# A change to a kernel

A Trainium2 kernel in Tile. Each change is traced through the code before it is run; then its result is given, and at the end why.

## The inputs

From the reference program:

~~~python
D_MODEL = 1024
BATCH = 1
SEQ = 512
DEPTH = 2
N_Q_HEADS = 8
N_KV_HEADS = 2
HEAD_DIM = 64
Q_GROUP = N_Q_HEADS // N_KV_HEADS
WINDOW = 128
BLOCK = 128
ROPE_THETA = 500000.0
ROT_DIM = HEAD_DIM // 4
ATTN_WIDTH = N_Q_HEADS * HEAD_DIM
KV_WIDTH = N_KV_HEADS * HEAD_DIM
NEG_INF = -1e30
CONV_WIDTH = D_MODEL // 2
CONV_K = 3
SSM_WIDTH = D_MODEL // 2
SSM_GROUP = 16
SSM_GROUPS = SSM_WIDTH // SSM_GROUP
SSM_STATE = 64
DT_MIN = 1e-3
DT_MAX = 1e-1
N_BRANCH = 3
GATE_WIDTH = N_BRANCH * D_MODEL
FFN_HIDDEN = -(-8 * D_MODEL // (3 * 256)) * 256
NORM_EPS = 1e-6
IN_SIZES = (ATTN_WIDTH, KV_WIDTH, KV_WIDTH, CONV_WIDTH, CONV_WIDTH, CONV_WIDTH, SSM_WIDTH, GATE_WIDTH)
IN_COLS = sum(IN_SIZES)
IN_SPLITS = tuple(int(v) for v in np.cumsum(IN_SIZES)[:-1])
DEPTH_2 = 1
ROPE_THETA_2 = 10000.0
EPS = 1e-6
ATTN_SCALE = HEAD_DIM ** -0.5
Q_BLOCK = 128
DSA_HEADS = 8
DSA_Q_RANK = 256
DSA_KV_RANK = 128
IDX_HEADS = 8
IDX_DIM = 64
DSA_TOPK_MAX = 256
NSA_HEADS = 8
CMP_BLOCK = 32
def setup_inputs(seed=0):
    out = dict(first_inputs(seed))
    for name, value in second_inputs(seed + 1).items():
        if name != "x":
            out[name + "_2"] = value
    return out
def setup_inputs(seed=0):
    import zlib
    import numpy as np
    out = dict(_drawn_inputs(seed))
    spreads = {}
    factors = {'b_gate': 5.421,
     'attn_sinks': 5.668,
     'ssm_a_re': 8.0,
     'ssm_b_re': 3.407,
     'ssm_b_im': 3.439,
     'ssm_c_re': 3.399,
     'ssm_c_im': 3.379,
     'ssm_log_dt': 2.7,
     'norm1_g_2': 3.794,
     'dsa_cq_g_2': 5.085,
     'dsa_ckv_g_2': 8.0,
     'idx_k_ln_g_2': 5.493,
     'idx_k_ln_b_2': 6.147,
     'dsa_qn_g_2': 8.0,
     'dsa_kn_g_2': 8.0,
     'nsa_cmp_pe_2': 8.0,
     'nsa_qn_g_2': 8.0,
     'nsa_kn_g_2': 8.0,
     'norm2_g_2': 8.0,
     'mem_norm_g_2': 8.0,
     'xq_norm_g_2': 8.0,
     'xk_norm_g_2': 8.0,
     'norm3_g_2': 9.64}
    for name, (base, spread) in spreads.items():
        noise = np.random.default_rng([zlib.crc32(name.encode()), seed]).standard_normal(out[name].shape)
        drawn = base * np.exp(spread * noise) if base else spread * noise
        out[name] = __import__('jax').numpy.asarray(drawn.astype(out[name].dtype))
    for name, factor in factors.items():
        out[name] = (out[name] * factor).astype(out[name].dtype)
    return out
~~~

## The kernel

This version passes the check below. Parts that the changes do not touch are left out, as marked.

~~~python
import math
from collections import deque
from contextlib import ExitStack
import numpy as np
import concourse.bass as bass
import concourse.tile as tile
from concourse import mybir
from concourse._compat import with_exitstack
FT = mybir.dt.float32
FR = mybir.dt.float32r
BF = mybir.dt.bfloat16
I32 = mybir.dt.int32
# ... lines 13 to 15 left out
PSUM = bass.MemoryType.PSUM
# ... lines 17 to 81 left out
def _constants():
# ... lines 83 to 114 left out
    C = np.concatenate([cos[:16], cos[:16], cos[16:], cos[16:]])
    S = np.concatenate([-sin[:16], sin[:16], -sin[16:], sin[16:]])
# ... lines 117 to 124 left out
def _host_pack(x, ins):
# ... lines 126 to 128 left out
    part = np.array([p + 16 if (p % 32) < 16 else p - 16 for p in range(64)])
# ... lines 130 to 234 left out
        for j, (key, k, c) in enumerate(sp):
            out[i, :, j * 128:(j + 1) * 128] = mats[key][k * 128:(k + 1) * 128, c * 128:(c + 1) * 128]
    return out
class _Net:
# ... lines 239 to 247 left out
        self.ps = P("psum", bufs=1, space=PSUM)
# ... lines 249 to 258 left out
        self.ws = 0
# ... lines 260 to 270 left out
    def rel(self, *ss):
        for s in ss:
            if isinstance(s, (list, tuple)):
                self.rel(*s)
            else:
                (self.free_r if s.dtype == FR else self.free_f).append(s)
# ... lines 277 to 279 left out
    def sa(self, name="sa"):
        t = self.ps.tile([128, 512], FT, tag="sa", bufs=2, name=name)
        return t
    def sb(self, name="sb"):
        t = self.ps.tile([128, 512], FT, tag="sb", bufs=2, name=name)
        return t
    def small(self, n=8, dt=FT, tag="st", bufs=4):
        n8 = -(-n // 8) * 8
        t = self.sp.tile([128, n8], dt, tag=f"{tag}{n8}", bufs=bufs, name=tag)
        t = t[:, :n]
        return t
# ... lines 291 to 336 left out
    def tick(self):
        for s in list(self.sides):
            try:
                next(s)
            except StopIteration:
                self.sides.remove(s)
    def side(self, g):
        self.sides.append(g)
        return g
    def run(self, g):
        for _ in g:
            self.tick()
    def drain(self, *gs):
        while any(g in self.sides for g in gs):
            self.tick()
    def prod(self, key, K, ms, rhs, evac, outer=True, kk=None, N=512):
        nc = self.nc
        ks = list(range(K)) if kk is None else list(kk)
        ms = list(ms)
        seq = []
        if outer:
            f = ms[:4]
            seq += [(k, m) for k in ks for m in f]
            ms = ms[4:]
        seq += [(k, m) for m in ms for k in ks]
        ps = {}
        for c0 in range(0, len(seq), 8):
            ch = seq[c0:c0 + 8]
            h, l = self.wnext([(self._key(key, m), k, self._col(key, m)) for k, m in ch])
            for j, (k, m) in enumerate(ch):
                first, last = k == ks[0], k == ks[-1]
                if first:
                    ps[m] = self.mm()
                rh, rl = rhs[k]
                wh, wl = h[:, j * 128:(j + 1) * 128], l[:, j * 128:(j + 1) * 128]
                p = ps[m][:, :N]
                nc.tensor.matmul(p, wh, rh, start=first, stop=False)
                nc.tensor.matmul(p, wh, rl, start=False, stop=False)
                nc.tensor.matmul(p, wl, rh, start=False, stop=last)
                if last:
                    evac(m, ps.pop(m))
            yield
# ... lines 379 to 387 left out
        nc.scalar.activation(h, src, AF.Copy, scale=1.0 if g is None else g)
# ... lines 389 to 393 left out
    def v(self, name, i=0, n=1):
        s, _ = _vec_layout()[name]
# ... lines 396 to 399 left out
    def rsqrt(self, out, ps, n, scale, eps, p=128):
        nc = self.nc
        bufs = 2 if n <= 8 else 1
# ... lines 403 to 405 left out
        V = nc.vector
        V.tensor_scalar(a, ps, scale, eps, op0=OP.mult, op1=OP.add)
        V.tensor_scalar(ii, a.bitcast(I32), 1, None, op0=OP.logical_shift_right)
# ... lines 409 to 413 left out
    def few(self, out, lhs, rhs, start=True, stop=True):
        for c in range(0, 128, 32):
            self.nc.tensor.matmul(out[c:c + 32], lhs[:, c:c + 32], rhs, start=start, stop=stop,
                                  skip_group_check=True)
    def tok_sums(self, ps, src, nblk=4):
# ... lines 419 to 426 left out
        ps = self.sa("pt")
# ... lines 428 to 455 left out
        ps = self.sb("nsum")
# ... lines 457 to 462 left out
        ps = self.sb("nb")
# ... lines 464 to 466 left out
def _gen_mix(N, i, X, st, st2, tab=None):
# ... lines 468 to 472 left out
    RS = st["rs"]
    xg = st["xg"]
    V, A, PE = nc.vector, nc.scalar, nc.tensor
# ... lines 476 to 486 left out
    for _ in range(3):
        next(g)
        N.tick()
    N.drain(fin)
    N.run(g)
    C, S = N.slot(), N.slot()
# ... lines 493 to 498 left out
        V.tensor_tensor(r, ps, RS, op=OP.mult)
        V.stream_shuffle(s, r, swap)
        V.tensor_tensor(r, r, C, op=OP.mult)
        V.tensor_tensor(s, s, S, op=OP.mult)
        V.tensor_tensor(r, r, s, op=OP.add)
        N.rel(s)
        return r
    def ev_kv(m, ps):
        if m == 0:
            kv["k"] = rope(ps)
        elif m == 1:
            vc = N.slot()
# ... lines 511 to 525 left out
        V.tensor_tensor(t, ps, RS, op=OP.mult)
# ... lines 527 to 546 left out
    def branch(b, key, y, last=None):
        Y = y
        for m0 in range(0, 8, 2):
# ... lines 550 to 555 left out
            def ev_y(m, ps):
# ... lines 557 to 564 left out
                if last is not None and m >= 6:
                    last(m)
            yield from N.prod(("g%d" % b, i), 8, (m0, m0 + 1), xg, ev_g, outer=False)
            if last is not None and m0 == 6:
                N.rel(st["xg"])
                for m in range(6):
                    last(m)
            yield from N.prod((key, i), 4, (m0, m0 + 1), Y, ev_y, outer=False)
    N.run(branch(1, "co", yc))
    N.rel(yc)
    N.drain(att)
    N.run(branch(0, "ao", out["o"]))
    N.rel(out["o"])
    N.drain(ssm_side)
# ... lines 579 to 587 left out
    def ev_glu(m, ps):
        t = N.slot()
        A.activation(t, ps, AF.Tanh, scale=0.5)
        V.scalar_tensor_tensor(t, t, 1.0, ys[m], op0=OP.add, op1=OP.mult)
        h, l = N.rslot(), N.rslot()
        A.activation(h, t, AF.Copy, scale=0.5)
        V.scalar_tensor_tensor(l, t, 0.5, h.bitcast(FT), op0=OP.mult, op1=OP.subtract)
        yg[m] = (h, l)
        N.rel(t, ys[m])
    N.run(N.prod(("glu", i), 4, range(4), ysp, ev_glu))
# ... lines 598 to 602 left out
    N.run(branch(2, "so", yg, fin_m))
    N.rel(yg, RS)
    def ev_mix(m, ps):
        V.scalar_tensor_tensor(X[m], ps, 0.5, X[m], op0=OP.mult, op1=OP.add)
        N.norm_add(st2, m, X[m], N.v(f"norm_ffn{i}", m))
    N.run(N.prod(("mix", i), 8, range(8), mg, ev_mix))
    N.rel(mg)
def _gen_attn1(N, i, qT, kv, out):
    nc = N.nc
    V, A, PE = nc.vector, nc.scalar, nc.tensor
    yield
    ps = N.sa("vt")
    vt = N.slot()
    for b in range(4):
        PE.transpose(ps[:, b * 128:(b + 1) * 128], kv["vc"][:, b * 128:(b + 1) * 128], N.ident)
    A.activation(vt, ps, AF.Copy)
    N.rel(kv["vc"])
    k = kv["k"]
    yield
    out["o"] = [(N.rslot(), N.rslot()) for _ in range(4)]
    def probs(n, P):
        off = 128 if n == 0 else 0
        den = N.small(32, tag="dn", bufs=2)
        for u in range(2):
            pp = [N.mm("s1").rearrange("p (h k) -> p h k", h=2) for h in range(2)]
            for w in range(2):
                for h in range(2):
                    hs = slice(64 * h, 64 * h + 64)
                    PE.matmul(pp[h][:, w, off:], qT[2 * u + w][hs, n * 128:(n + 1) * 128],
                              k[hs, n * 128 - 128 + off:(n + 1) * 128], start=True, stop=True)
            for h, ps in enumerate(pp):
                j = 4 * h + 2 * u
                q = N.small(8, tag="at")
# ... lines 636 to 658 left out
    def values(n, P):
        o = N.sb("ot")
        T = {}
        bs = [1] if n == 0 else [0, 1]
        for s in range(len(bs) + 1):
            if s < len(bs):
                for h in range(2):
                    pt = N.sa("pt")
                    for t in range(4):
                        c = (t % 2) * 256 + bs[s] * 128
                        PE.transpose(pt[:, t * 128:(t + 1) * 128], P[t // 2, h][:, c:c + 128], N.ident)
                    T[s, h] = N.slot()
                    A.activation(T[s, h], pt, AF.Copy)
                if s == len(bs) - 1:
                    N.rel(list(P.values()))
            if s:
                for h in range(2):
                    v0 = (n - 1 + bs[s - 1]) * 128 + 64 * h
                    PE.matmul(o[64 * h:64 * h + 64], vt[:, v0:v0 + 64], T[s - 1, h], start=(s == 1),
# ... lines 678 to 682 left out
    for n in range(5):
        P = {}
        a = probs(n, P) if n < 4 else iter(())
        b = iter(()) if prev is None else values(n - 1, prev)
        while True:
            more = [next(g, 1) for g in (a, b)]
# ... lines 689 to 693 left out
def _ssm_tables(N, i):
    nc = N.nc
    V = nc.vector
# ... lines 697 to 704 left out
    def ts(a, s1, s2=None, op0=OP.mult, op1=None, out=None, dt=FT):
        o = new(dt) if out is None else out
        if s2 is None:
# ... lines 708 to 711 left out
    def tt(a, b, op, out=None):
        o = new() if out is None else out
        V.tensor_tensor(o, a, b, op=op)
        return o
    def stt(a, s, b, op0, op1, out=None):
        o = new() if out is None else out
        V.scalar_tensor_tensor(o, a, s, b, op0=op0, op1=op1)
# ... lines 719 to 731 left out
    def sincos(x):
# ... lines 733 to 737 left out
        r2 = tt(r, r, OP.mult)
        s = ts(r2, 2.755731922398589e-06)
        for k in (-1.984126984126984e-04, 8.333333333333333e-03, -1.6666666666666666e-01):
            stt(s, k, r2, OP.add, OP.mult, out=s)
        stt(s, 1.0, r, OP.add, OP.mult, out=s)
        c = ts(r2, -2.755731922398589e-07)
        for k in (2.48015873015873e-05, -1.388888888888889e-03, 4.1666666666666664e-02, -0.5):
            stt(c, k, r2, OP.add, OP.mult, out=c)
# ... lines 746 to 788 left out
        V.tensor_tensor(t1, xr, yr, op=OP.mult)
        V.tensor_tensor(t2, xi, yi, op=OP.mult)
        V.tensor_tensor(orr, t1, t2, op=OP.subtract)
        V.tensor_tensor(t1, xr, yi, op=OP.mult)
        V.tensor_tensor(t2, xi, yr, op=OP.mult)
        V.tensor_tensor(oi, t1, t2, op=OP.add)
# ... lines 795 to 803 left out
    nc.sync.dma_start(Br[:, :256], N.T["sb"][i, 0])
    nc.sync.dma_start(Bi[:, :256], N.T["sb"][i, 1])
# ... lines 806 to 814 left out
    for z, b in enumerate((BBr, BBi)):
        t = N.cp.tile([128, 16, 2, 16], FT, tag=f"bbz{z}", name="bbz")
        nc.gpsimd.memset(t, 0.0)
        for h in range(2):
            hs = slice(64 * h, 64 * h + 64)
            V.tensor_copy(t[hs, :, h], v3(b)[hs])
# ... lines 821 to 830 left out
    for _ in range(3):
# ... lines 832 to 859 left out
    N.ssm_t[i] = T
def _gen_ssm(N, i, Ud, Yd, Kd, out):
    nc = N.nc
    V, A, PE, G = nc.vector, nc.scalar, nc.tensor, nc.gpsimd
# ... lines 864 to 872 left out
    for r in range(4):
# ... lines 874 to 884 left out
        V.tensor_tensor(v4(Xr), pw(PWr, 1), b3(BBr), op=OP.mult)
        V.tensor_tensor(v4(t1), pw(PWi, 1), b3(BBi), op=OP.mult)
        V.tensor_tensor(Xr, Xr, t1, op=OP.subtract)
        V.tensor_tensor(v4(Xi), pw(PWr, 1), b3(BBi), op=OP.mult)
        V.tensor_tensor(v4(t1), pw(PWi, 1), b3(BBr), op=OP.mult)
        V.tensor_tensor(Xi, Xi, t1, op=OP.add)
        yield
        BL = []
        for X in (Xr, Xi):
            ps = N.sb("bl")
            for a in range(4):
                PE.transpose(ps[:, a * 128:(a + 1) * 128], X[:, a * 128:(a + 1) * 128], N.ident)
            b = N.slot()
            A.activation(b, ps, AF.Copy)
# ... lines 899 to 902 left out
        ps = N.sb("v")
        for a in range(4):
            for z in range(2):
                for h in range(2):
                    PE.matmul(ps[64 * h:64 * h + 64, z * 256 + a * 64:z * 256 + a * 64 + 64],
# ... lines 908 to 914 left out
        V.tensor_tensor(z2(ta), p2, wb(Wr), op=OP.mult)
        V.tensor_tensor(z2(tb), p2, wb(Wi), op=OP.mult)
# ... lines 917 to 923 left out
        V.tensor_tensor_scan(tb, rb, ta, 0.0, op0=OP.mult, op1=OP.add)
        V.tensor_tensor(z2(ta), z2(tb), wb(Wr), op=OP.mult)
        V.tensor_tensor(z2(rb), z2(tb), wb(Wi), op=OP.mult)
        av, bv = [q.rearrange("p (z a k) -> p z a k", z=2, a=4) for q in (ta, rb)]
        Ss = [N.slot(), N.slot()]
        for z in range(2):
            G.memset(Ss[z], 0.0)
            sv = Ss[z].rearrange("p (a h k) -> p a h k", a=4, h=2)
            for h in range(2):
                hs = slice(64 * h, 64 * h + 64)
                V.tensor_tensor(sv[hs, :, h, 1:], av[hs, z, :, :63], bv[hs, 1 - z, :, :63],
# ... lines 935 to 938 left out
        V.tensor_tensor(v4(CLr), pw(PWr, 0), c3(Cr), op=OP.mult)
        V.tensor_tensor(v4(t1), pw(PWi, 0), c3(Ci), op=OP.mult)
        V.tensor_tensor(CLr, CLr, t1, op=OP.subtract)
        V.tensor_tensor(v4(CLi), pw(PWr, 0), c3(Ci), op=OP.mult)
        V.tensor_tensor(v4(t1), pw(PWi, 0), c3(Cr), op=OP.mult)
# ... lines 944 to 948 left out
        ps = N.sb("k")
        for a in range(4):
            for z, CL in enumerate((CLr, CLi)):
                PE.matmul(ps[32 * a:32 * a + 32, :128], T["bz"][z][:, 4 * r + a].rearrange("p h c -> p (h c)"),
                          CL[:, a * 128:(a + 1) * 128], start=(z == 0), stop=(z == 1), skip_group_check=True)
        ks = N.slot()
        A.activation(ks[:, :128], ps[:, :128], AF.Copy)
# ... lines 956 to 966 left out
        ps = N.sb("y")
# ... lines 968 to 970 left out
        for a in range(4):
            c = slice(a * 128, (a + 1) * 128)
            for z, CL in enumerate((CLr, CLi)):
                PE.matmul(ps[:, c], CL[:, c], Ss[z][:, c], start=False, stop=(z == 1), skip_group_check=True)
        yt = N.slot()
        A.activation(yt, ps, AF.Copy)
# ... lines 977 to 988 left out
def _gen_ffn(N, i, X, st, st2, g_next, norm_add):
    nc = N.nc
    V, A = nc.vector, nc.scalar
    fin = N.side(N.norm_fin(st))
    next(fin)
    RS, xg = st["rs"], st["xg"]
    parts = [range(0, 8), range(8, 16), range(16, 22)]
    for p, js in enumerate(parts):
# ... lines 997 to 1011 left out
        g = N.prod(lambda k: ((("gt", "up")[k % 2], i), k // 2), 8, ks, xg, ev, outer=(p == 0))
        if p == 0:
            for _ in range(3):
                next(g)
                N.tick()
            N.drain(fin)
        N.run(g)
        if p == len(parts) - 1:
            N.rel(st["xg"], RS)
# ... lines 1021 to 1025 left out
        N.run(N.prod(("fo", i), None, range(8), R, ev_o, kk=js))
        N.rel([a[j] for j in js])
def _gen_att2(N, X, st, st2, gg, mem=None):
    nc = N.nc
    V, A, PE, G = nc.vector, nc.scalar, nc.tensor, nc.gpsimd
    xg = st["xg"]
    half2 = N.c("half2")
# ... lines 1033 to 1035 left out
    rcq, rkv, rki = rows[:, 12:16], rows[:, 16:20], rows[:, 20:24]
    r2 = rows[:, 24:32]
    S1 = N.slot()
# ... lines 1039 to 1041 left out
    def norms():
        yield
        ps = N.sb("nsum")
        for k, key in enumerate(("acc", "acc2")):
            N.tok_sums(lambda b: ps[:, 4 * k + b:4 * k + b + 1], st[key])
            N.rel(st[key])
        s2, r1 = N.small(4, tag="sq", bufs=2), N.small(4, tag="r1", bufs=2)
        N.rsqrt(rf, ps[:, 0:4], 4, 1.0 / D, EPS)
        V.tensor_tensor(s2, ps[:, 4:8], rf, op=OP.mult)
        V.tensor_tensor(s2, s2, rf, op=OP.mult)
        N.rsqrt(r1, s2, 4, 1.0 / D, EPS)
        V.tensor_tensor(s1, rf, r1, op=OP.mult)
        V.tensor_tensor(s1q, s1, s1, op=OP.mult)
        yield
        ps = N.sb("nb")
        N.bcast(lambda b: s1[:, b:b + 1].to_broadcast([128, 128]), S1, ps)
# ... lines 1058 to 1061 left out
    def residual():
# ... lines 1063 to 1065 left out
        ps = N.sb("nb")
# ... lines 1067 to 1073 left out
    C, S = N.slot(), N.slot()
    nc.sync.dma_start(C, N.T["rope"][2])
    nc.sync.dma_start(S, N.T["rope"][3])
    swap = [(p + 16) % 32 for p in range(32)]
    def rope(src, g=None):
        q, s = N.slot(), N.slot()
        V.stream_shuffle(s, src, swap)
        if g is None:
            V.tensor_tensor(q, src, C, op=OP.mult)
            V.tensor_tensor(s, s, S, op=OP.mult)
        else:
            V.scalar_tensor_tensor(q, src, N.v(g), C, op0=OP.mult, op1=OP.mult)
            V.scalar_tensor_tensor(s, s, N.v(g + "s"), S, op0=OP.mult, op1=OP.mult)
        V.tensor_tensor(q, q, s, op=OP.add)
        N.rel(s)
        return q
    def fetch(ps):
        q = N.slot()
        A.activation(q, ps, AF.Copy)
# ... lines 1093 to 1097 left out
    lat = {}
    def ev_lat(m, ps):
        if m == 3:
            lat["kx"] = N.slot()
            A.activation(lat["kx"][:96], ps[:96], AF.Copy)
        else:
            lat["sq", m] = square(ps)
            lat[m] = N.split(ps, N.v("cq_g", m) if m < 2 else N.v("ckv_g"))
    def latents():
        kx = lat["kx"]
        ps = N.sb("ls")
        for b in range(4):
            c = slice(b * 128, (b + 1) * 128)
            N.few(ps[:, b:b + 1], lat["sq", 0][:, c], ones1, stop=False)
            N.few(ps[:, b:b + 1], lat["sq", 1][:, c], ones1, start=False)
            N.few(ps[:, 4 + b:5 + b], lat["sq", 2][:, c], ones1)
        N.rel([lat["sq", m] for m in range(3)])
        kt = N.sb("kt")
        for b in range(4):
            PE.transpose(kt[:, b * 96:(b + 1) * 96], kx[:96, b * 128:(b + 1) * 128], N.ident[:96, :96])
# ... lines 1118 to 1122 left out
        m4, a = N.small(8, tag="mu", bufs=2), N.small(12, tag="la", bufs=2)
# ... lines 1124 to 1137 left out
        V.tensor_tensor(r2[:, 0:4], rcq, rcq, op=OP.mult)
        V.tensor_tensor(r2[:, 4:8], rkv, rkv, op=OP.mult)
        V.tensor_tensor(q.rearrange("p (b h c) -> p b h c", b=4, h=2),
                        dv[:, :, None, :].to_broadcast([128, 4, 2, 64]),
                        rki[:, :, None, None].to_broadcast([128, 4, 2, 64]), op=OP.mult)
        V.scalar_tensor_tensor(tk[:, :, 0:8], tk[:, :, 0:8], 512.0 ** -0.5, b4(rcq, 8), op0=OP.mult, op1=OP.mult)
        A.activation(tk[:, :, 8:32], tk[:, :, 8:32], AF.Tanh, scale=0.5)
        V.tensor_scalar(tk[:, :, 8:32], tk[:, :, 8:32], 1.0, 0.5, op0=OP.add, op1=OP.mult)
        lat["tok"] = tk
        yield
        ps = N.sb("kb")
        for b in range(4):
            PE.transpose(ps[:, b * 128:(b + 1) * 128], q[:, b * 128:(b + 1) * 128], N.ident)
        A.activation(d, ps, AF.Identity, bias=N.v("ln_b"), scale=N.v("ln_g"))
        N.rel(q)
        lat["ki"] = rope(d)
        N.rel(d)
    qn, qd, qi = [None] * 4, [None] * 4, [None] * 4
    rqn = N.keep([128, 4, 4, 2], FT, "rqn")
    rqd = N.keep([128, 4, 4, 2], FT, "rqd")
# ... lines 1158 to 1168 stand in the diff
        V.scalar_tensor_tensor(v(a), v(src), 1.0 / div, bc(rowq), op0=OP.mult, op1=OP.mult)
        N.rsqrt(out, a, n, 1.0, EPS)
        V.scalar_tensor_tensor(v(out), v(out), mul, bc(row), op0=OP.mult, op1=OP.mult)
    def ev_q(key, dst, rr, g, row, rowq):
        def ev(m, ps):
            x, sq = fetch(ps), square(ps)
            dst[m] = rope(x, g)
            N.rel(x)
            head_sums(key, m, sq)
            if m == 3:
                fold(rr.rearrange("p b t h -> p (b t h)"), hs_ps.pop(key)[:, :32], 32, 64, row, rowq, -0.125)
        return ev
    def ev_qi(m, ps):
        x = fetch(ps)
        qi[m] = rope(x)
        N.rel(x)
    kk, vt = {}, {}
    krow = N.keep([128, 16], FT, "krow")
    def ev_k(m, ps):
        x, sq = fetch(ps), square(ps)
        kk[m] = rope(x, ("nk1", "nk2")[m])
        N.rel(x)
        head_sums("k", m, sq, 2)
        if m == 1:
            N.side(k_norm())
    def k_norm():
        fold(krow, hs_ps.pop("k")[:, :16], 16, 64, s1, s1q, 1.0)
        yield
        for m in range(2):
            ps = N.sb("kb")
            rv = krow.rearrange("p (b k h) -> p b k h", k=2, h=2)
            for b in range(4):
                for h in range(2):
                    PE.matmul(ps[64 * h:64 * h + 64, b * 128:(b + 1) * 128],
# ... lines 1203 to 1206 left out
    def values():
        ps = [N.mm("vv"), N.mm("vv")]
        for c in range(2):
            h, l = N.wnext([((nm, 2), k, 0) for k in range(4 * c, 4 * c + 4) for nm in ("vs", "vw")])
            for j in range(4):
                k = 4 * c + j
                wh, wl = h[:, j * 256:(j + 1) * 256], l[:, j * 256:(j + 1) * 256]
                for b in range(4):
                    xh, xl = [q[:, b * 128:(b + 1) * 128] for q in xg[k]]
                    p = ps[b // 2][:, (b % 2) * 256:(b % 2) * 256 + 256]
                    first = k == 0 and b % 2 == 0
                    PE.matmul(p, xh, wh, start=first, stop=False, skip_group_check=True)
                    PE.matmul(p, xl, wh, start=False, stop=False, skip_group_check=True)
                    PE.matmul(p, xh, wl, start=False, stop=(k == 7), skip_group_check=True)
# ... lines 1221 to 1226 left out
    def latent_kv():
        h, l = N.wnext([(("ukv", 2), 0, 0)])
        ch, cl = lat[2]
        ps = N.mm("uk")
        for b in range(4):
            c = slice(b * 128, (b + 1) * 128)
            PE.matmul(ps[:, c], ch[:, c], h[:, :128], start=True, stop=False, skip_group_check=True)
            PE.matmul(ps[:, c], cl[:, c], h[:, :128], start=False, stop=False, skip_group_check=True)
            PE.matmul(ps[:, c], ch[:, c], l[:, :128], start=False, stop=True, skip_group_check=True)
        N.rel(lat[2])
        t, q = N.slot(), N.slot()
        p4 = v4(ps)
        A.activation(v4(t[:, 256:]), p4[:, :, 0:64], AF.Square)
        V.tensor_tensor(v4(t[:, :256]), p4[:, :, 64:], b4(rkv, 64), op=OP.mult)
        vt["d"] = t
        a = N.small(8, tag="kd", bufs=2)
        V.tensor_reduce(a[:, 0:4], v4(t[:, 256:]), axis=AX.X, op=OP.add)
        V.scalar_tensor_tensor(a[:, 4:8], a[:, 0:4], 1.0 / 64, r2[:, 4:8], op0=OP.mult, op1=OP.mult)
        N.rsqrt(a[:, 0:4], a[:, 4:8], 4, 1.0, EPS)
        V.tensor_tensor(a[:, 0:4], a[:, 0:4], rkv, op=OP.mult)
        V.tensor_tensor(q.rearrange("p (b h c) -> p b h c", b=4, h=2),
                        p4[:, :, None, 0:64].to_broadcast([128, 4, 2, 64]),
                        a[:, 0:4][:, :, None, None].to_broadcast([128, 4, 2, 64]), op=OP.mult)
        yield
        ps = N.sb("kb")
        for b in range(4):
            PE.transpose(ps[:, b * 128:(b + 1) * 128], q[:, b * 128:(b + 1) * 128], N.ident)
        kk["d"] = rope(ps, "dkn")
        N.rel(q)
    cmp = {}
# ... lines 1257 to 1260 left out
    def load_cmp(z):
        ws = []
        for c in range(4):
            w = N.slot()
            for h in range(2):
                nc.sync.dma_start(w[64 * h:64 * h + 64], N.T["wcmp"][z, :, c])
            ws.append(w)
        return ws
    def ev_cmp(m, ps):
        raw = N.slot()
        V.tensor_tensor(raw, ps, S1, op=OP.mult)
        s, _ = _vec_layout()["pe"]
        kp = [N.slot(), N.slot()]
        for a in range(2):
            pe = N.vec[:, s + m * 32 + a * 16:s + m * 32 + a * 16 + 16][:, None, :].to_broadcast([128, 32, 16])
            V.tensor_tensor(kp[a].rearrange("p (n b) -> p n b", b=16), raw.rearrange("p (n b) -> p n b", b=16), pe,
                            op=OP.add)
        N.rel(raw)
# ... lines 1279 to 1285 stand in the diff
                n = 32 - a
                w = ws[c // 2][:, ((c % 2) * 4 + j) * 64:((c % 2) * 4 + j) * 64 + 64]
# ... lines 1288 to 1300 stand in the diff
        PE.matmul(ps[:, :128], N.c("stack"), part[:, :128], start=True, stop=True)
        if z == 1:
            vb = vbm[:, :512].rearrange("p (h t d) -> p h t d", h=2, t=4)
            G.memset(vb, 0.0)
            for t in range(4):
                r = slice(32 * t, 32 * t + 32)
                A.activation(vb[r, :, t, :], ps[r, :128].rearrange("p (h d) -> p h d", h=2), AF.Copy)
            cmp["v"] = vb
            N.rel(part)
            return
        k = part[:, 128:256]
        A.activation(k, ps[:, :128], AF.Copy)
        sm = N.small(4, tag="cm", bufs=2)
        for h in range(2):
            A.activation(part[:, 256 + 64 * h:320 + 64 * h], k[:, 64 * h:64 * h + 64], AF.Square,
                         accum_out=sm[:, h:h + 1])
        N.rsqrt(sm[:, 2:4], sm[:, 0:2], 2, 1.0 / 64, EPS)
        for h in range(2):
            V.scalar_tensor_tensor(k[:, 64 * h:64 * h + 64], k[:, 64 * h:64 * h + 64], sm[:, 2 + h:3 + h],
                                   N.v("nk0", 64 * h, 64), op0=OP.mult, op1=OP.mult)
        kv = k.rearrange("p (g a i) -> p g a i", a=2, i=16)
        sw = part[:, 256:384]
# ... lines 1323 to 1328 left out
        V.tensor_tensor(k, k, sw, op=OP.add)
        yield
        ps = N.sb("ct")
        PE.transpose(ps[:, :32], k[:32], N.ident[:32, :32])
        kc = N.keep([128, 32], FT, "kc")
        A.activation(kc, ps[:, :32], AF.Copy)
        N.rel(part)
        cmp["k"] = kc
# ... lines 1337 to 1339 left out
    def index():
        tk = lat["tok"]
        V.tensor_copy(bias[:, 0, :128], N.mask1[:, 128:])
        for n in range(1, 4):
            w = (n + 1) * 128
            for t in range(4):
                ps = [N.mm("ix"), N.mm("ix")]
                for h in range(2):
                    hs = slice(64 * h, 64 * h + 64)
                    PE.matmul(ps[h][:, :w], qi[t][hs, n * 128:(n + 1) * 128], lat["ki"][hs, :w], start=True, stop=True)
                for h in range(2):
                    r = N.slot()
                    A.activation(r[:, :w], ps[h][:, :w], AF.Relu)
                    hd = 2 * t + h
                    if hd == 0:
                        acc[n] = N.slot()
                        V.tensor_scalar(acc[n][:, :w], r[:, :w], tk[:, n, 0:1], None, op0=OP.mult)
                    else:
                        V.scalar_tensor_tensor(acc[n][:, :w], r[:, :w], tk[:, n, hd:hd + 1], acc[n][:, :w],
                                               op0=OP.mult, op1=OP.add)
                    N.rel(r)
                yield
            V.tensor_tensor(acc[n][:, w - 128:w], acc[n][:, w - 128:w], N.c("mask1")[:, 128:], op=OP.add)
        N.rel(qi, lat["ki"])
    def choose():
        for n in range(1, 4):
            a, w = acc[n], (n + 1) * 128
            m8 = N.keep([128, 8], FT, "m8")
            for r in range(16):
                V.max(m8, a[:, :w])
                V.match_replace(a[:, :w], m8, a[:, :w], -3.0e38)
                yield
            V.tensor_scalar(bias[:, n, :w], a[:, :w], -2.0e38, NEG, op0=OP.is_gt, op1=OP.mult)
            sel.add(n)
            N.rel(a)
            yield
    def attend(units, q, k_of, v_of, rr, mask, done, nbr):
        P, PT, OT, den = {}, {}, {}, {}
        ns = len(units)
        for s in range(ns + 2):
            if s < ns:
# ... lines 1381 to 1384 left out
                for h in range(2):
                    hs = slice(64 * h, 64 * h + 64)
                    PE.matmul(ps[h][:, :w], q[t][hs, n * 128:(n + 1) * 128], k_of[br][hs, :w], start=True, stop=True)
            if 1 <= s <= ns:
                n1, _, _ = units[s - 1]
                w1 = (n1 + 1) * 128
                PT[s - 1] = []
                for h, p in enumerate(P.pop(s - 1)):
                    pt = N.sa("pt")
                    for b in range(n1 + 1):
                        PE.transpose(pt[:, b * 128:(b + 1) * 128], p[:, b * 128:(b + 1) * 128], N.ident)
# ... lines 1396 to 1398 left out
                    else:
                        A.activation(T[:, :w1], pt[:, :w1], AF.Copy)
                    N.rel(p)
                    PT[s - 1].append(T)
            if s >= 2:
                n2, br2, t2 = units[s - 2]
                if t2 == 0:
                    OT[n2, br2] = N.sb("ot")
                o = OT[n2, br2]
                for h, T in enumerate(PT.pop(s - 2)):
# ... lines 1409 to 1414 left out
            if s < ns:
                if t == 0:
                    den[n, br] = N.small(16, tag="dn", bufs=3)
                f = N.small(8, tag="sm", bufs=4)
# ... lines 1419 to 1425 left out
                for h, p in enumerate(P[s]):
# ... lines 1427 to 1442 left out
    gate = lambda n, br: lat["tok"][:, n, 8:32].rearrange("p (h r) -> p h r", r=3)[:, :, br]
    def compressed():
        for n in range(4):
            pp = [N.mm("c0"), N.mm("c1")]
            for t in range(4):
                for h in range(2):
                    hs = slice(64 * h, 64 * h + 64)
                    N.few(pp[h][:, t * 32:t * 32 + 32], qn[t][hs, n * 128:(n + 1) * 128], cmp["k"][hs])
            p, q = N.slot(), N.small(24, tag="cp", bufs=2)
            for h in range(2):
                pv = p[:, h * 128:h * 128 + 128].rearrange("p (t k) -> p t k", t=4)
                V.scalar_tensor_tensor(pv, pp[h][:, :128].rearrange("p (t k) -> p t k", t=4), -1.0,
                                       rqn[:, n, :, h:h + 1].to_broadcast([128, 4, 32]), op0=OP.mult, op1=OP.mult)
            yield
            p3 = p[:, :256].rearrange("p (a k) -> p a k", a=8)
            s0 = _cst_layout()["maskc"][0] + n * 32
            V.tensor_tensor(p3, p3, N.cst[:, s0:s0 + 32][:, None, :].to_broadcast([128, 8, 32]), op=OP.add)
            V.tensor_reduce(q[:, 0:8], p3, axis=AX.X, op=OP.max)
            V.tensor_tensor(p3, p3, q[:, 0:8][:, :, None].to_broadcast([128, 8, 32]), op=OP.subtract)
            A.activation(p[:, :256], p[:, :256], AF.Exp)
            yield
            V.tensor_reduce(q[:, 8:16], p3, axis=AX.X, op=OP.add)
            V.reciprocal(q[:, 16:24], q[:, 8:16])
            s0 = _cst_layout()["valid"][0] + n
            V.scalar_tensor_tensor(q[:, 16:24], q[:, 16:24], N.cst[:, s0:s0 + 1], gate(n, 0), op0=OP.mult, op1=OP.mult)
            ps = N.sb("cpt")
            for h in range(2):
                PE.transpose(ps[:, h * 128:h * 128 + 128], p[:, h * 128:h * 128 + 128], N.ident)
            A.activation(p[:, 256:], ps[:, :256], AF.Copy)
            yield
            ps = N.sb("oc")
            for h in range(2):
                PE.matmul(ps[:, h * 256:h * 256 + 256], p[:, 256 + h * 128:384 + h * 128],
                          cmp["v"][:, h].rearrange("p t d -> p (t d)"), start=True, stop=True, skip_group_check=True)
            N.rel(p)
            put(n, ps, q[:, 16:24])
            yield
    def nsa_done(n, br, o, q):
        V.reciprocal(q[:, 8:16], q[:, 0:8])
        V.tensor_tensor(q[:, 8:16], q[:, 8:16], gate(n, 1 + br), op=OP.mult)
        put(n, o, q[:, 8:16])
    def dsa_done(n, br, o, q):
        V.reciprocal(q[:, 8:16], q[:, 0:8])
        Od[n] = N.slot()
        V.tensor_tensor(h8(Od[n]), h8(o), q[:, 8:16][:, :, None].to_broadcast([128, 8, 64]), op=OP.mult)
    def turn(src, k0):
        for t in range(4):
            O[k0 + t] = (N.rslot(), N.rslot())
            N.heads_back(src, t, O[k0 + t])
            yield
        N.rel([src[n] for n in range(4)])
    nsd = N.side(norms())
    g = N.prod(lambda m: ((("cq", 2), 0), (("cq", 2), 1), (("ckv", 2), 0), (("kx2", 2), 0))[m], 8, range(4), xg, ev_lat)
    for _ in range(3):
        next(g)
        N.tick()
    N.run(g)
# ... lines 1500 to 1539 stand in the diff
        yield from turn(Os, 4)
        yield from residual()
        yield from N.prod(("wo", 2), None, range(8), O, ev_o1, kk=(4, 5, 6, 7), outer=False)
    def ev_o1(m, ps):
        V.tensor_tensor(X[m], ps, X[m], op=OP.add)
    fill = half_out()
    def ahead(n):
        while n not in sel:
            next(ch)
        return bias[:, n, :(n + 1) * 128]
    for _ in attend([(n, 0, t) for n in range(4) for t in range(4)], qd, [kk["d"]],
                    lambda br, b, h: vt["d"][:, b * 64:b * 64 + 64], rqd, ahead, dsa_done, 1):
        for _ in range(2):
            next(ch, None)
        for _ in range(1):
            next(fill, None)
    N.rel(qd, kk["d"], vt["d"])
    N.run(fill)
    N.drain(*list(N.sides))
    def ev_o(m, ps):
        V.tensor_tensor(X[m], ps, X[m], op=OP.add)
        N.norm_add(st2, m, X[m], N.v("norm2", m))
    for _ in turn(Od, 0):
        pass
    N.run(N.prod(("wo", 2), None, range(8), O, ev_o, kk=(0, 1, 2, 3)))
    N.rel([O[k] for k in range(8)])
def _gen_memkv(N, M):
    nc = N.nc
    V, A, PE = nc.vector, nc.scalar, nc.tensor
# ... lines 1569 to 1577 left out
    for m in range(8):
# ... lines 1579 to 1584 left out
        A.activation(h, x, AF.Copy, scale=g)
        V.scalar_tensor_tensor(l, x, g, h.bitcast(FT), op0=OP.mult, op1=OP.subtract)
# ... lines 1587 to 1595 left out
    ps = N.sb("ms")
    N.tok_sums(lambda b: ps[:, b:b + 1], acc, nblk=2)
    N.rel(acc)
    rm = N.small(4, tag="rm", bufs=2)
# ... lines 1600 to 1603 left out
    gq = N.small(1, tag="gq", bufs=2)
# ... lines 1605 to 1607 left out
    sm = N.small(16, tag="xr", bufs=2)
    def ev_k(m, ps):
        sq = N.slot()
        A.activation(sq[:, :256], ps[:, :256], AF.Square)
        A.activation(kview(m), ps[:, :256], AF.Copy)
        ps = N.sb("ks")
        N.tok_sums(lambda b: ps[:, b:b + 1], sq, nblk=2)
        N.rel(sq)
        V.tensor_tensor(sm[:, 2 * m:2 * m + 2], ps[:, :2], rq, op=OP.mult)
    yield from N.prod(("xk", 2), 8, range(4), mp, ev_k, outer=False, N=256)
# ... lines 1618 to 1621 left out
    for t in range(4):
        ps = N.sb("kb")
# ... lines 1624 to 1628 left out
    for c in range(4):
        h, l = N.wnext([(("xv", 2), k, m) for k in (2 * c, 2 * c + 1) for m in range(4)])
        for j in range(2):
            k = 2 * c + j
            wh, wl = h[:, j * 512:(j + 1) * 512], l[:, j * 512:(j + 1) * 512]
            for b in range(2):
                mh, ml = [q[:, b * 128:(b + 1) * 128] for q in mp[k]]
                PE.matmul(pv[b], mh, wh, start=(k == 0), stop=False)
                PE.matmul(pv[b], ml, wh, start=False, stop=False)
                PE.matmul(pv[b], mh, wl, start=False, stop=(k == 7))
        yield
    for b in range(2):
        A.activation(vs[b], pv[b], AF.Copy, scale=rm[:, b:b + 1])
    N.rel(hold)
    M.update(ks=ks, kview=kview, vs=vs)
def _gen_mem2(N, X, st, st2, M):
    nc = N.nc
    V, A, PE = nc.vector, nc.scalar, nc.tensor
    ks, kview, vs = M["ks"], M["kview"], M["vs"]
    xg = st["xg"]
    qs = [None] * 4
    rq = N.keep([128, 4, 4], FT, "rxq")
    fin = N.side(N.norm_fin(st))
    O = [(N.rslot(), N.rslot()) for _ in range(4)]
    def q_norm(t, q):
        sq = N.slot()
        A.activation(sq, q, AF.Square)
        yield
        ps = N.sb("qs")
        N.tok_sums(lambda b: ps[:, b:b + 1], sq)
        N.rel(sq)
        r = N.small(4, tag="qr", bufs=4)
# ... lines 1661 to 1665 left out
    def ev_q(m, ps):
        q = N.slot()
        A.activation(q, ps, AF.Copy)
        qs[m] = q
        N.side(q_norm(m, q))
    N.run(N.prod(("xq", 2), 8, range(4), xg, ev_q))
    N.rel(xg, st["rs"])
    N.drain(*list(N.sides))
# ... lines 1674 to 1676 left out
    for s in range(ns + 3):
        if s < ns:
            t, n = units[s]
            ps = N.mm("xs")
            PE.matmul(ps[:, :256], qs[t][:, n * 128:(n + 1) * 128], kview(t), start=True, stop=True)
        if 2 <= s < ns + 2:
            p = P.pop(s - 2)
            pt = N.sa("pt")
            for b in range(2):
                PE.transpose(pt[:, b * 128:(b + 1) * 128], p[:, b * 128:(b + 1) * 128], N.ident)
            T = N.slot()
            A.activation(T[:, :256], pt[:, :256], AF.Copy)
            N.rel(p)
            PT[s - 2] = T
        if s >= 3:
            t2, n2 = units[s - 3]
            T = PT.pop(s - 3)
            if n2 == 0:
                OT[t2] = N.sa("ot")
            o = OT[t2]
            for b in range(2):
                PE.matmul(o[:, n2 * 128:(n2 + 1) * 128], vs[b][:, t2 * 128:(t2 + 1) * 128],
                          T[:, b * 128:(b + 1) * 128], start=(b == 0), stop=(b == 1), skip_group_check=True)
            N.rel(T)
            if n2 == 3:
                A.activation(O[t2][0], o, AF.Copy)
                V.tensor_tensor(O[t2][1], o, O[t2][0].bitcast(FT), op=OP.subtract)
        if s < ns:
            f = N.small(8, tag="xm", bufs=8)
# ... lines 1706 to 1715 left out
        N.tick()
    N.rel(qs, vs[1])
    def ev_o(m, ps):
        V.tensor_tensor(X[m], ps, X[m], op=OP.add)
        N.norm_add(st2, m, X[m], N.v("norm3", m))
    N.run(N.prod(("xo", 2), 4, range(8), O, ev_o))
    N.rel(O)
def _gen_mlp2(N, X, st, out):
    nc = N.nc
    V, A = nc.vector, nc.scalar
    fin = N.side(N.norm_fin(st))
    next(fin)
    RS, xg = st["rs"], st["xg"]
    for p in range(4):
# ... lines 1730 to 1737 left out
        g = N.prod(("fi", 2), 8, js, xg, ev, outer=(p == 0))
        if p == 0:
            for _ in range(3):
                next(g)
                N.tick()
            N.drain(fin)
        N.run(g)
        if p == 3:
            N.rel(xg, RS)
# ... lines 1747 to 1750 left out
        N.run(N.prod(("f2", 2), None, range(8), a, ev_o, kk=js))
        N.rel([a[j] for j in js])
@with_exitstack
def tile_two_blocks(ctx: ExitStack, tc: tile.TileContext, T, out, nch, parts=None, dump=None):
    nc = tc.nc
    N = _Net(ctx, tc, T, nch)
    parts = parts or ("mix0", "ffn0", "mix1", "ffn1", "att2", "mem2", "mlp2")
    V, A = nc.vector, nc.scalar
    N.ssm_t = {}
    N.vec = N.keep([128, _vec_layout()["_n"][0]], FT, "vec")
    nk = _cst_layout()["_n"][0]
    N.cst = N.keep([128, -(-nk // 16) * 16], FT, "cst")[:, :nk]
    X = [N.slot() for _ in range(8)]
# ... lines 1764 to 1774 left out
    N.ident = N.c("ident")
    N.ones1 = N.c("ones2")[:, :1]
    N.mask1 = N.keep([128, 256], BF, "mask1")
    wz = N.keep([128, 512], BF, "warm", "ssmc")
    nc.gpsimd.memset(wz, 0.0)
    ps = N.mm("warm")
    for _ in range(16):
# ... lines 1782 to 1791 left out
    def norm_add2(st, m, x, _):
        st["xg"][m] = N.split(x, gg[:, m:m + 1])
        for key, g in (("acc", 1.0), ("acc2", N.v("norm_final", m))):
            if key not in st:
                st[key] = N.slot()
                A.activation(st[key], x, AF.Square, scale=g)
            else:
                q = N.slot()
                A.activation(q, x, AF.Square, scale=g)
                V.tensor_tensor(st[key], st[key], q, op=OP.add)
# ... lines 1802 to 1807 left out
    if parts[0] in ("mix0", "mix1"):
        tab = _ssm_tables(N, int(parts[0][3]))
        with tc.high_priority(offset=-600):
            next(tab)
    V.tensor_tensor(gg, N.v("norm_final", 0, 8), N.v("norm1", 0, 8), op=OP.mult)
    V.tensor_copy(N.mask1, N.c("mask1"))
    for i in range(DEPTH):
# ... lines 1815 to 1819 left out
        if f"ffn{i}" in parts:
            st2 = N.new_norm()
            if i + 1 < DEPTH and f"mix{i + 1}" in parts:
                N.side(_ssm_tables(N, i + 1))
            if i + 1 < DEPTH:
                _gen_ffn(N, i, X, st, st2, lambda m: N.v(f"norm_mix{i + 1}", m), N.norm_add)
                N.drain(*N.sides)
# ... lines 1827 to 1829 left out
    if "att2" in parts:
        st2 = N.new_norm()
        M = {}
        mem = _gen_memkv(N, M) if "mem2" in parts else None
        _gen_att2(N, X, st, st2, gg, mem)
        st = st2
    if "mem2" in parts:
        st2 = N.new_norm()
        if "att2" not in parts:
            M = {}
            for _ in _gen_memkv(N, M):
# ... lines 1841 to 1852 left out
def kernel(**inputs):
# ... lines 1854 to 1856 left out
    from concourse import mybir as _mybir
    from concourse.bass_utils import run_bass_kernel_spmd as _run
# ... lines 1859 to 1871 left out
~~~

## The check

Each version is built for the chip and then run in the instruction-level simulator with its race detector on. The run must end, and the outputs must be finite and agree with the reference within bounds. A version can fail by a data race, a semaphore race, a deadlock, NaN or inf, wrong values, a read of memory that it has not written, or a refusal by the build. The simulator fills memory that was never written with NaN and refuses most reads of bytes that still belong to an earlier tile. Tile gives a tile its slot at its first write; tiles of one tag take their slots in the order in which the code first writes them, while other ready work may be reordered; a deadlock over slots is found when the kernel is built. The race detector takes semaphore waits and drains, with what follows from them, as order. Queue order serves between TensorE's matmuls and transposes, except in the row-tile case below; on another engine it does not order a compute instruction's write after an earlier compute instruction's read, whatever the distance. It also counts as data races, when nothing orders them, two engines on one PSUM bank and 32-partition quadrant, reads included; two matmuls from different row tiles of one tiling mode into one bank and quadrant; and two Pool instructions in which different Q7 cores both read or both write the same 16 partitions, the cores being counted from each operand's start partition. A wait on an engine's compute instruction covers its earlier compute instructions. Most reads of SBUF or PSUM bytes last written under another tensor's name are refused, padding included.

## Change 1, to the kernel above

~~~diff
--- before.py
+++ after.py
@@ -1158,11 +1158,13 @@
     hs_ps = {}
     def head_sums(key, t, sq, k=4):
         if t == 0:
-            hs_ps[key] = N.sa("hs")
+            hs_ps[key] = N.small(8 * k, tag="hs", bufs=2)
+        ps = N.sb("hs")
         for b in range(4):
-            c = (b * k + t) * 2
-            N.few(hs_ps[key][:, c:c + 2], sq[:, b * 128:(b + 1) * 128], half2)
+            N.few(ps[:, 2 * b:2 * b + 2], sq[:, b * 128:(b + 1) * 128], half2)
         N.rel(sq)
+        V.tensor_copy(hs_ps[key].rearrange("p (b k h) -> p b k h", b=4, h=2)[:, :, t],
+                      ps[:, :8].rearrange("p (b h) -> p b h", b=4))
     def fold(out, src, n, div, row, rowq, mul):
         a = N.small(n, tag="fo", bufs=2)
         v, bc = v4, lambda x: b4(x, n // 4)
@@ -1279,7 +1281,8 @@
         cmp["kp", m] = kp
     def compress(z, ws):
         kp = cmp.pop(("kp", z))
-        ps = [N.sa("cmp"), N.sa("cmp")]
+        pc = N.sa("cmp")
+        ps = [pc[:, 0:64], pc[:, 64:128]]
         for c in range(8):
             for j in range(4):
                 a, b = divmod(4 * c + j, 16)
@@ -1288,13 +1291,12 @@
                 for h in range(2):
                     hs = slice(64 * h, 64 * h + 64)
                     lhs = kp[a][hs].rearrange("p (n b) -> p n b", b=16)[:, a:, b]
-                    PE.matmul(ps[h][32 * j:32 * j + n, :64], lhs, w[hs], start=(c == 0), stop=(c == 7),
+                    PE.matmul(ps[h][32 * j:32 * j + n], lhs, w[hs], start=(c == 0 and h == 0), stop=(c == 7),
                               skip_group_check=True)
             if c % 2:
                 yield
         part = N.slot()
-        for h in range(2):
-            A.activation(part[:, 64 * h:64 * h + 64], ps[h][:, :64], AF.Copy)
+        A.activation(part[:, :128], pc[:, :128], AF.Copy)
         N.rel(kp, ws)
         yield
         ps = N.sb("cs")
@@ -1500,40 +1502,43 @@
     N.drain(nsd)
     lt = N.side(latents())
     N.run(N.prod(("qn", 2), 8, range(4), xg, ev_q("n", qn, rqn, "nqn", s1, s1q), outer=False))
-    ws = load_cmp(0)
     N.drain(lt)
-    N.run(N.prod(lambda m: ((("kc", 2), ("vc", 2))[m], 0), 8, range(2), xg, ev_cmp, outer=False))
-    N.rel(S1)
-    cs = N.side(compress(0, ws))
-    N.run(N.prod(("iq", 2), 2, range(4), lat, ev_qi, outer=False))
-    N.drain(cs)
-    ix = N.side(index())
-    N.run(N.prod(("uq", 2), 2, range(4), lat, ev_q("d", qd, rqd, "dqn", rcq, r2[:, 0:4]), outer=False))
-    N.rel(lat[0], lat[1])
-    N.run(latent_kv())
-    ws = load_cmp(1)
     N.run(N.prod(lambda m: ((("ks", "kw")[m], 2), 0), 8, range(2), xg, ev_k, outer=False))
     N.run(values())
-    N.rel(xg, C, S)
-    N.drain(ix)
-    N.drain(N.side(compress(1, ws)))
+    N.run(N.prod(("iq", 2), 2, range(4), lat, ev_qi, outer=False))
     N.drain(*list(N.sides))
-    N.side(compressed())
-    ch = choose()
-    if mem is not None:
-        next(mem)
+    def products():
+        ws = load_cmp(0)
+        yield from N.prod(lambda m: ((("kc", "vc")[m], 2), 0), 8, range(2), xg, ev_cmp, outer=False)
+        N.rel(S1, xg)
+        yield from compress(0, ws)
+        ws = load_cmp(1)
+        yield
+        yield from compress(1, ws)
+        N.side(compressed())
+        yield from N.prod(("uq", 2), 2, range(4), lat, ev_q("d", qd, rqd, "dqn", rcq, r2[:, 0:4]), outer=False)
+        N.rel(lat[0], lat[1])
+        yield from latent_kv()
+        N.rel(C, S)
+        if mem is not None:
+            yield from mem
+    def keys():
+        for k, _ in enumerate(index()):
+            if k % 2:
+                yield
+        yield from choose()
+    ch = keys()
+    fill = products()
     units = [(n, br, t) for n in range(4) for br in range(2) for t in range(4)]
     na = attend(units, qn, [kk[0], kk[1]],
                 lambda br, b, h: vt[b // 2][:, (b % 2) * 256 + br * 128 + 64 * h:(b % 2) * 256 + br * 128 + 64 * h + 64],
                 rqn, lambda n: maskw[:, 384 - 128 * n:], nsa_done, 2)
-    for k, _ in enumerate(na):
+    for _ in na:
         N.tick()
         next(ch, None)
-        if mem is not None and k % 4 == 4 - 1:
-            next(mem, None)
-    if mem is not None:
-        for _ in mem:
-            N.tick()
+        next(fill, None)
+    for _ in fill:
+        N.tick()
     N.drain(*list(N.sides))
     N.rel(qn, kk[0], kk[1], vt[0], vt[1])
     def half_out():
~~~

### Trace

1. The diff, hunk by hunk.
- Hunk 1, `head_sums`: the running sums move from one PSUM tile of tag "sa" to an SBUF tile `N.small(8 * k, tag="hs", bufs=2)`. Each call takes a fresh PSUM tile of tag "sb", writes columns 0..7 with `few`, and adds a `V.tensor_copy` from PSUM into the SBUF tile.
- Hunk 2, `compress`: two "sa" tiles become one tile `pc`, with views `pc[:, 0:64]` and `pc[:, 64:128]`.
- Hunk 3, `compress`: the matmul output drops `:64`; `start` becomes `c == 0 and h == 0`; one ScalarE copy of `pc[:, :128]` replaces two copies.
- Hunk 4, schedule of `_gen_att2`: the ks/kw products, `values` and iq run first. kc/vc, both `compress` calls, uq, `latent_kv` and `mem` move into `products()`; `index` and `choose` move into `keys()`. Both are stepped inside the `attend` loop. The releases of `S1`, `xg`, `C`, `S` move.

2. Hunk 1, layout. The old column was `c = (b * k + t) * 2`, plus h. The new view `"p (b k h) -> p b k h", b=4, h=2` indexed `[:, :, t]` addresses (b·k + t)·2 + h. For k = 4: b=0, t=0 gives columns 0-1; b=2, t=1 gives 18-19; b=3, t=3 gives 30-31, in a tile of 32 columns (tag "hs32"). For k = 2: b=3, t=1 gives 14-15 in a tile of 16 (tag "hs16"). The readers take `[:, :32]` after m == 3 and `[:, :16]` after m == 1, when every t has been copied. Both layout and coverage match.

3. Hunk 1, legality and accumulation. The copy reads fp32 from PSUM on VectorE with one tensor input and writes SBUF, which is legal. Each `few` call issues four matmuls with `start=True, stop=True` onto `out[c:c + 32]`, columns 2b..2b+1. A later start clears bits in the bank but nothing accumulates, so columns 0..7 keep their data on all 128 partitions; the copy reads `ps[:, :8]` only. All four matmuls contract over `sq` from partition 0, one row tile. `fold` now has an SBUF `src`; its second operand comes through `b4`, whose line is left out, from full-partition tiles. Tag "hs32" holds at most keys "n" then "d" with `bufs=2`. This hunk is sound.

4. Hunks 2 and 3, where the outputs land. `sa` allocates `[128, 512]` fp32: 512 × 4 = 2048 bytes a partition, exactly one bank. `pc[:, 0:64]` is bytes 0-255 and `pc[:, 64:128]` bytes 256-511 of that same bank. First trip, c=0, j=0: `divmod(0, 16)` gives a=0, b=0, n=32. The h=0 matmul writes partitions 0-31, columns 0-63; the h=1 matmul writes partitions 0-31, columns 64-127. Middle trip, c=4, j=2: `divmod(18, 16)` gives a=1, b=2, n=31, partitions 64-94 for both h. Last trip, c=7, j=3: a=1, b=15, partitions 96-126 for both h. On every trip the two h matmuls write one bank and one quadrant, j.

5. Hunk 3, the written-bits. Does the second group survive without its own start? In quadrant j the first matmul is c=0, h=0 with `start=True`; it clears the bits of the bank on that quadrant and sets columns 0-63. Then c=0, h=1 has `start=False`, finds columns 64-127 clear and overwrites. No further start reaches quadrant j, since other j write other quadrants. From c=1 on both add. The Trainium skill, PSUM — Partial Sum Buffer, names this idiom: first flag only on the first matmul in a bank and quadrant, groups on disjoint columns. At c=0..3, n=32, so all 128 partitions of columns 0-127 are written before `A.activation(part[:, :128], pc[:, :128], AF.Copy)`. The accumulation logic gives the right sums and the copy reads nothing unwritten.

6. Hunk 3, the row tiles. The operands are `lhs = kp[a][hs]...` and `w[hs]` with `hs = slice(64 * h, 64 * h + 64)`. For h=0 both start at SBUF partition 0, for h=1 at partition 64, each with a contraction of 64 and at most 32 output partitions. The Trainium skill, TensorE: Matmul & The Clock Gate, states that the row position of the tile follows the partition at which the operands start. So h=0 runs in row tile 0 and h=1 in row tile 64, of the same tiling mode, and they are issued back to back in `for h in range(2)`.

7. Is anything ordering those two matmuls? Both are TensorE instructions with no instruction of another engine between them and no wait written in the loop. They touch disjoint columns, so neither depends on the other's bytes. Tile gives two TensorE instructions on one bank queue order only. The Trainium skill, PSUM — Partial Sum Buffer, states that different row tiles cannot access one bank at the same time, that software must synchronise them, and that such writes into one bank and quadrant raised the collision error. The check likewise refuses queue order across row tiles and counts this pair as a data race. The removed line `ps = [N.sa("cmp"), N.sa("cmp")]` was what kept the two row tiles in separate live tiles, hence separate banks. With `pc` shared, the pair at c=0, j=0 of `compress(0, ws)` is a race, and it recurs 32 times a call.

8. Hunk 4, PSUM slots. Can tag "sa" with `bufs=2` deadlock? `pc` holds one slot over the yields at c = 1, 3, 5, 7. Meanwhile `attend` takes `pt = N.sa("pt")` twice a step; each is written by transposes and freed by its copy, with no dependence on `pc`, so the two rotate through the one remaining slot. For "sb": `OT[n2, br2]` holds one slot over four steps. The tiles "hs", "cs", "ct", "kb", "cpt" and "oc" are each written and read within one step of their generator, so they share the other slot. The definition of `mm`, the `pv` allocation in `_gen_memkv` and parts of `attend` are left out. The printed lines show no cycle.

9. Hunk 4, producers before readers. `attend` on the nsa units needs `qn`, `rqn`, `kk[0]`, `kk[1]`, `vt`; all are traced before `N.drain(*list(N.sides))`, and `k_norm` is finished by then too. `xg` and `S1` are released after the kc/vc product, their last printed reader, with `values` already run. `C` and `S` are released after `latent_kv`, whose `rope(ps, "dkn")` is the last use. `index` needs `qi` and `lat["ki"]`, both done. `compressed` is added after both `compress` calls set `cmp["k"]` and `cmp["v"]`. `ahead(n)` calls `next(ch)` until n is in `sel`; the 32 units give 34 steps, `index` takes 6 of them, and `choose` continues on the same generator. The definitions of `put` and `sel` and the slot pool size are left out.

10. Weighing. Hunk 1 closes, and the bit handling in `compress` closes. The reordering shows no fault on the printed lines; a slot shortage at build would come earlier but is only possible. The shared bank in `compress` puts matmuls of row tiles 0 and 64 into one bank and quadrant on every schedule, starting with the first trip. The forecast is a data race reported on PSUM between the h=0 and h=1 matmuls into `pc`.

Verdict before the run: it fails with a data race (chance of passing: 5 in 100).

### Result

The version failed with a data race.

~~~text
PsumBankConflict: PSUM bank conflict (core 0): PE WRITE(cmp_12861) and the earlier PE WRITE(cmp_12861) both use PSUM bank 6, partitions 0-31, and nothing orders them: the earlier instruction is PE instruction #7843 and engine PE is only synchronized with PE instructions through #7839. PSUM collision: two Tensor Engine matmuls from different row tiles (stationary operands at SBUF partitions 0 and 64, tiling mode 64x32) write the same PSUM bank quadrant (partitions 0-31 and 0-31) without ordering. The PE array runs different row tiles of one tiling mode concurrently; on trn2 this is NRT error 1004 (PSUM_COLLISION) at 4 or more fp32 columns per matmul and silently wrong sums at 1-2 columns.
Prior Instruction I-12862 :  PE Matmult wait:S[DMAHW6_49]>=1216 out=[dt.float32@cmp_12861_set:[[512, 32], [1, 64]]] in=[dt.float32@f33_105_set:[[512, 64], [1, 64]], dt.float32@f24_96_set:[[512, 64], [16, 32]]] start_tensor_calc=True stop_tensor_calc=False tile_size=(64, 32) tile_position=(0, 0) 
Current Instruction I-12863 :  PE Matmult wait:S[DMAHW7_49]>=1216 out=[dt.float32@cmp_12861_set+64:[[512, 32], [1, 64]]] in=[dt.float32@f33_105_set+32768:[[512, 64], [1, 64]], dt.float32@f24_96_set+32768:[[512, 64], [16, 32]]] start_tensor_calc=False stop_tensor_calc=False tile_size=(64, 32) tile_position=(64, 0) 
~~~

## Trying a fix

Steps 6 and 7 found this fault. I-12862 (h=0, start, position (0, 0)) and I-12863 (h=1, no start, position (64, 0), output +64) write `cmp_12861` in bank 6, partitions 0-31. The repair must keep the two row tiles from writing one bank and quadrant with only queue order between them; the try separates their banks, without holding both "sa" slots over yields.

~~~diff
--- before.py
+++ after.py
@@ -1282,6 +1282,6 @@
     def compress(z, ws):
         kp = cmp.pop(("kp", z))
-        pc = N.sa("cmp")
-        ps = [pc[:, 0:64], pc[:, 64:128]]
+        pc = [N.sa("cmp"), N.mm("cmp")]
+        ps = [q[:, :64] for q in pc]
         for c in range(8):
             for j in range(4):
@@ -1292,10 +1292,11 @@
                     hs = slice(64 * h, 64 * h + 64)
                     lhs = kp[a][hs].rearrange("p (n b) -> p n b", b=16)[:, a:, b]
-                    PE.matmul(ps[h][32 * j:32 * j + n], lhs, w[hs], start=(c == 0 and h == 0), stop=(c == 7),
+                    PE.matmul(ps[h][32 * j:32 * j + n], lhs, w[hs], start=(c == 0), stop=(c == 7),
                               skip_group_check=True)
             if c % 2:
                 yield
         part = N.slot()
-        A.activation(part[:, :128], pc[:, :128], AF.Copy)
+        for h in range(2):
+            A.activation(part[:, 64 * h:64 * h + 64], ps[h], AF.Copy)
         N.rel(kp, ws)
         yield
~~~

Two live PSUM tiles never share a bank, so row tiles 0 and 64 write apart, and each starts its own sums. One "sa" slot stays for `pt`. `prod` with `outer=True` keeps four `mm` tiles open, so likely four slots exist; one held here leaves three for the pairs of `attend` and `index`. No SBUF slot is added. A deadlock through left-out lines, or a later fault in the reordered schedule, remains possible but less likely than a pass. Chance of passing: 80 in 100.

The patched version passed the check.

The run confirms that the two row tiles no longer meet in one bank and that the build finds slots for the added `mm` tile; the patched version was not run on a chip. The patch cures the fault and gives up the one-bank packing and the single copy of hunks 2 and 3. Its count of slots rested on the left-out `mm` and on left-out lines of `attend`, as "likely" allowed. Whether two "sa" tiles held over the yields would have passed in the new schedule was not run; the runs show only that separate banks are enough.

## Why change 1 failed

The rule comes from the page named in step 7: different row tiles of one tiling mode must not write one bank and quadrant together, and disjoint columns do not help. The kernel before the change issued the same pair, protected by the two live tiles of `[N.sa("cmp"), N.sa("cmp")]`. A chip would be harmed too: that page reports error 1004 at 4 or more fp32 columns a matmul, and these write 64.

The trace in hindsight. The forecast was right. Steps 6 and 7 decided it, and both hold. Steps 3, 8 and 9 rested partly on left-out lines (`b4`, `mm`, `pv`, `put`, `sel`, the slot pool) and said so. The runs settle the doubt of step 10: the build found no slot shortage or cycle, in the failing version or in the patched version. The patched version keeps `head_sums` and the new schedule and passed, which agrees with steps 2, 3 and 9 in the simulator, though neither hunk was run alone. The single-start idiom of step 5 is absent from `compress` in the patched version, so there it was not run to an output; `values` keeps the same idiom with `first = k == 0 and b % 2 == 0` and passed.

To carry over. When a change packs two PSUM accumulators into one bank, check the start partitions of the operands of the matmuls that write them, not only the start flags. Matmuls from different row tiles of one tiling mode into one bank and quadrant, with only queue order between them, collide even on disjoint columns.
